# A change to a kernel

A Trainium2 kernel in Tile for eight cores. Each change is traced through the code before it is run; then its result is given, and at the end why.

## The inputs

From the reference program:

~~~python
D_MODEL = 1024
BATCH = 1
SEQ = 2048
DEPTH = 1
HEAD_DIM = 64
FOX_HEADS = 8
DIFF_HEADS = 4
FOX_WIDTH = FOX_HEADS * HEAD_DIM
DIFF_WIDTH = DIFF_HEADS * 2 * HEAD_DIM
MIX_WIDTH = FOX_WIDTH + DIFF_WIDTH
IN_WIDTH = 3 * FOX_WIDTH + FOX_HEADS + 3 * DIFF_WIDTH
D_FF = ((8 * D_MODEL // 3 + 255) // 256) * 256
BLOCK_Q = 128
EPS = 1e-6
kernel_name = "fox_diffattn_hybrid_adaln"
_drawn_inputs = setup_float32
def setup_float32(seed: int = 0) -> dict:
    key = jax.random.key(0)
    ks = jax.random.split(key, 20)
    f32 = jnp.float32
    nrm = lambda k, shape, s: jax.random.normal(k, shape, f32) * s
    d = D_MODEL
    return {
        "x": nrm(ks[0], (BATCH, SEQ, d), 1.0),
        "c": nrm(ks[1], (BATCH, d), 1.0),
        "ln1_g": 1.0 + nrm(ks[2], (DEPTH, d), 0.02),
        "ln2_g": 1.0 + nrm(ks[3], (DEPTH, d), 0.02),
        "w_ada": nrm(ks[4], (DEPTH, d, 6 * d), 0.5 * d ** -0.5),
        "b_ada": nrm(ks[5], (DEPTH, 6 * d), 0.02),
        "w_in": nrm(ks[6], (DEPTH, d, IN_WIDTH), d ** -0.5),
        "b_f": 1.5 + nrm(ks[7], (DEPTH, FOX_HEADS), 0.1),
        "fox_qk_g": 1.0 + nrm(ks[8], (DEPTH, 2, HEAD_DIM), 0.02),
        "diff_qk_g": 1.0 + nrm(ks[9], (DEPTH, 2, HEAD_DIM), 0.02),
        "diff_lam": nrm(ks[10], (DEPTH, 4, HEAD_DIM), 0.1),
        "diff_norm_g": 1.0 + nrm(ks[11], (DEPTH, 2 * HEAD_DIM), 0.02),
        "w_out": nrm(ks[12], (DEPTH, MIX_WIDTH, d), MIX_WIDTH ** -0.5),
        "w_gate": nrm(ks[13], (DEPTH, d, D_FF), d ** -0.5),
        "w_up": nrm(ks[14], (DEPTH, d, D_FF), d ** -0.5),
        "w_down": nrm(ks[15], (DEPTH, D_FF, d), D_FF ** -0.5),
    }
def setup_float32(seed=0):
    import zlib
    import numpy as np
    out = dict(_drawn_inputs(seed))
    spreads = {}
    factors = {'ln1_g': 8.0,
     'ln2_g': 8.0,
     'b_f': 8.0,
     'fox_qk_g': 8.0,
     'diff_qk_g': 8.0,
     'diff_lam': 3.723,
     'diff_norm_g': 26.131}
    for name, (base, spread) in spreads.items():
        noise = np.random.default_rng([zlib.crc32(name.encode()), seed]).standard_normal(out[name].shape)
        drawn = base * np.exp(spread * noise) if base else spread * noise
        out[name] = __import__('jax').numpy.asarray(drawn.astype(out[name].dtype))
    for name, factor in factors.items():
        out[name] = (out[name] * factor).astype(out[name].dtype)
    return out
def setup_inputs():
    return {k: jnp.asarray(v).astype(jnp.bfloat16) for k, v in setup_float32(0).items()}
~~~

## The kernel

This version passes the check below.

~~~python
import numpy as np
import concourse.bass as bass
import concourse.tile as tile
from concourse import mybir
AF = mybir.ActivationFunctionType
ALU = mybir.AluOpType
AX = mybir.AxisListType
BF = mybir.dt.bfloat16
FH = mybir.dt.float16
F32 = mybir.dt.float32
PSUM = bass.MemoryType.PSUM
ALL = [list(range(8))]
D = 1024
S = 2048
NF = 22
EPS = 1e-6
SC = 64.0
NEG = -1.0e30
def input_shard_spec():
    return {}
def kernel(tc, ins, outs):
    nc = tc.nc
    out = outs[0]
    pid = nc.sync.partition_id()
    slopes = np.array([2.0 ** (-2.0 * (r // 2 + 1)) for r in range(8)])
    pidx = np.arange(128)
    tab = np.zeros((8, 128, 18), np.float32)
    for r in range(8):
        for t in range(16):
            tab[r, :, t] = slopes[r] / SC * (128 * t + pidx)
        tab[r, :, 16] = 1.0 if r % 2 == 0 else 0.0
        tab[r, :, 17] = 0.0 if r % 2 == 0 else 1.0
    tabd = nc.inline_tensor(tab, name="percore")
    cst = np.zeros((128, 4, 128), np.float32)
    cst[:, 0] = np.eye(128)
    cst[:, 1] = pidx[:, None] <= pidx[None, :]
    cst[:, 2] = np.where(pidx[:, None] <= pidx[None, :], 0.0, NEG)
    cst[:, 3] = np.where(pidx[None, :] <= pidx[:, None], 0.0, NEG)
    cstd = nc.inline_tensor(cst, name="consts")
    with (
        tc.tile_pool(name="perm", bufs=1) as perm,
        tc.tile_pool(name="psum", bufs=1, space=PSUM) as pp,
        tc.tile_pool(name="dram", bufs=1, space=bass.MemoryType.DRAM) as dram,
    ):
        csf = perm.tile([128, 2, 128], F32, name="csf")
        idf = csf[:, 0, :]
        trif = csf[:, 1, :]
        idb = perm.tile([128, 128], BF, name="idb")
        idh = perm.tile([128, 128], FH, name="idh")
        onesf = perm.tile([128, 128], F32, name="onesf")
        onesb = perm.tile([128, 128], BF, name="onesb")
        pc = perm.tile([128, 18], F32, name="pc")
        nc.vector.memset(onesf[:], 1.0)
        nc.vector.memset(onesb[:], 1.0)
        gate = perm.tile([128, 8, 2816], BF, name="gate")
        wout = perm.tile([128, 8, D], BF, name="wout", tag="wo")
        recv = [perm.tile([128, 8, 192], BF, name=f"recv{g}") for g in range(2)]
        xown = perm.tile([128, 2, D], BF, name="xown")
        x2 = perm.tile([128, 2, D], F32, name="x2")
        g1b = perm.tile([128, D], BF, name="g1b")
        g2b = perm.tile([128, D], BF, name="g2b")
        mod48 = perm.tile([128, 48], F32, name="mod48")
        r16 = perm.tile([128, 16], F32, name="r16")
        a1 = perm.tile([128, 8], F32, name="a1")
        a2 = perm.tile([128, 8], F32, name="a2")
        vecT = perm.tile([128, 65], F32, name="vecT")
        small = perm.tile([128, 64], F32, name="small")
        modrow = perm.tile([4, 128], F32, name="modrow")
        modrow2 = perm.tile([4, 128], F32, name="modrow2")
        gdn = perm.tile([128, 1], F32, name="gdn")
        mhalf = perm.tile([128, 1], F32, name="mhalf")
        nc.vector.memset(mhalf[:], -0.5)
        epsc = perm.tile([128, 1], F32, name="epsc")
        nc.vector.memset(epsc[:], EPS)
        def rstd_ln(dst, ssq, n):
            nc.scalar.activation(dst, ssq, AF.Ln, bias=epsc[:], scale=1.0 / n)
            nc.scalar.activation(dst, dst, AF.Exp, scale=-0.5)
        def rstd_of(dst, ssq, n):
            nc.gpsimd.tensor_scalar(dst, ssq, 1.0 / n, EPS, ALU.mult, ALU.add)
            nc.gpsimd.tensor_tensor(dst, dst, mhalf[:, 0:1].to_broadcast(list(dst.shape)) if len(dst.shape) == 2 else mhalf[:, 0:1].unsqueeze(2).to_broadcast(list(dst.shape)), ALU.pow)
        nc.scalar.preload_act_table_set("natural_log_exp_and_others")
        attp = tc.tile_pool(name="attp", bufs=1)
        att = attp.__enter__()
        earlyp = tc.tile_pool(name="early", bufs=1, side="right")
        early = earlyp.__enter__()
        x0 = ins["x"][0]
        vecc = early.tile([8, 128], BF, name="vecc")
        vec = early.tile([128, 128], BF, name="vec")
        modrecv = early.tile([4, 8, 128], F32, name="modrecv", tag="u", bufs=2)
        modrecv2 = att.tile([4, 8, 128], F32, name="modrecv2")
        cmask = att.tile([128, 512], BF, name="cmask")
        maskT = att.tile([128, 128], BF, name="maskT")
        nc.scalar.dma_start(csf[:], cstd[:, 0:2, :])
        nc.scalar.dma_start(vecc[:], ins["c"][0].rearrange("(a b) -> a b", b=128))
        wada = early.tile([128, 8, 256], BF, name="wada", tag="xT2")
        wsrc = ins["w_ada"][0].rearrange("(k p) n -> p k n", p=128)
        nc.sync.dma_start(wada[:], wsrc[:, :, bass.ds(pid * 256, 256)])
        xst = early.tile([128, 2, D], BF, name="xst", tag="xT1")
        nc.sync.dma_start(xst[:], x0[bass.ds(pid * 256, 256), :].rearrange("(q p) d -> p q d", p=128))
        nc.scalar.dma_start(vec[0:8, :], ins["ln1_g"][0].rearrange("(a b) -> a b", b=128))
        nc.scalar.dma_start(vec[16:64, :], ins["b_ada"][0].rearrange("(a b) -> a b", b=128))
        nc.scalar.dma_start(vec[8:16, :], ins["ln2_g"][0].rearrange("(a b) -> a b", b=128))
        nc.scalar.dma_start(vec[64:65, :], ins["diff_norm_g"][0].unsqueeze(0))
        xn = []
        def loadx(t):
            xt = early.tile([128, D], BF, name=f"xn{t}", tag="xn", bufs=5)
            nc.sync.dma_start(xt[:], x0[128 * t:128 * t + 128, :])
            xn.append(xt)
        for t in range(4):
            loadx(t)
        wraw = early.tile([128, 8, 449], BF, name="wraw")
        w0 = ins["w_in"][0].rearrange("(k p) n -> p k n", p=128)
        for dst, n, off in ((0, 64, pid * 64), (64, 64, pid * 64 + 512), (128, 64, pid * 64 + 1544),
                            (192, 64, pid * 64 + 2056), (256, 1, pid + 1536), (257, 64, pid * 64 + 1024),
                            (321, 128, (pid // 2) * 128 + 2568)):
            nc.sync.dma_start(wraw[:, :, dst:dst + n], w0[:, :, bass.ds(off, n)], allow_slow_non_contiguous=True)
        bfb = early.tile([128, 1], BF, name="bfb")
        nc.sync.dma_start(bfb[:], ins["b_f"][:, bass.ds(pid, 1)].to_broadcast([128, 1]), allow_slow_non_contiguous=True)
        nc.sync.dma_start(pc[:], tabd[bass.ds(pid, 1), :, :].rearrange("a p c -> (a p) c"))
        gqt = early.tile([4, 64], BF, name="gqt")
        nc.sync.dma_start(gqt[0:2, :], ins["fox_qk_g"][0])
        nc.sync.dma_start(gqt[2:4, :], ins["diff_qk_g"][0])
        lamb = early.tile([128, 4, 64], BF, name="lamb")
        nc.sync.dma_start(lamb[:], ins["diff_lam"][:].to_broadcast([128, 4, 64]))
        csl = early.tile([128, 2, 128], F32, name="csl")
        nc.sync.dma_start(csl[:], cstd[:, 2:4, :])
        wadb = early.tile([128, 8, 512], BF, name="wadb", tag="xT3")
        for t in range(4, 16):
            loadx(t)
            if t == 7:
                nc.sync.dma_start(wadb[:], wsrc[:, :, bass.ds(pid * 512 + 2048, 512)])
        nc.vector.tensor_copy(idb[:], idf)
        nc.vector.tensor_copy(idh[:], idf)
        xv = x0.rearrange("(g a s p) d -> g a s p d", g=2, a=8, s=8)
        for g in range(2):
            nc.sync.dma_start(
                xown[:, g, :],
                xv[g][:, bass.ds(pid, 1), :, :].rearrange("a s p d -> a (s p) d"),
            )
        nc.sync.dma_start(wout[:], ins["w_out"][0].rearrange("(k p) n -> p k n", p=128))
        gsrc = ins["w_gate"][0].rearrange("(k p) n -> p k n", p=128)
        for k in range(8):
            nc.sync.dma_start(gate[:, k, :], gsrc[:, k, :])
        xT = {}
        def xtrans(t):
            c, q = divmod(t, 4)
            if q == 0:
                xT[c] = early.tile([128, 8, 512], BF, name=f"xT{c}", tag=f"xT{c}")
            ps = pp.tile([128, 8, 128], BF, name="psx", tag=("s1", "s2")[t % 2], bufs=2)
            for k in range(8):
                nc.tensor.transpose(ps[:, k, :], xn[t][:, 128 * k:128 * k + 128], idb[:])
            if t >= 4 or t % 2 == 1:
                nc.scalar.copy(xT[c][:, :, 128 * q:128 * q + 128], ps[:])
            else:
                nc.vector.tensor_copy(xT[c][:, :, 128 * q:128 * q + 128], ps[:])
        psc = pp.tile([128, 8], BF, name="psc", tag="tp")
        nc.tensor.transpose(psc[:], vecc[:], idb[0:8, 0:8])
        cT = small[:, 24:32]
        nc.vector.tensor_copy(cT, psc[:])
        nc.vector.tensor_scalar(small[:, 0:8], cT, -1.0, 80.0, ALU.mult, ALU.min)
        nc.scalar.activation(small[:, 0:8], small[:, 0:8], AF.Exp)
        nc.vector.tensor_scalar(small[:, 0:8], small[:, 0:8], 1.0, None, ALU.add)
        nc.vector.reciprocal(small[:, 8:16], small[:, 0:8])
        condh = perm.tile([128, 8], FH, name="condh")
        nc.vector.tensor_tensor(condh[:], cT, small[:, 8:16], ALU.mult)
        for t in range(4):
            xtrans(t)
        psm = pp.tile([128, 8], F32, name="psm", tag="u")
        for j in range(2):
            for k in range(8):
                nc.tensor.matmul(psm[:, j:j + 1], wada[:, k, 128 * j:128 * j + 128], condh[:, k:k + 1],
                                 start=(k == 0), stop=(k == 7))
        junk = early.tile([128, 2, D], BF, name="junk", tag="wp")
        ss = small[:, 16:18]
        nc.vector.tensor_tensor_reduce(junk[:, 0, :], xst[:, 0, :], xst[:, 0, :], 1.0, 0.0, ALU.mult, ALU.add, ss[:, 0:1])
        nc.scalar.activation(junk[:, 1, :], xst[:, 1, :], AF.Square, accum_out=ss[:, 1:2])
        pay = perm.tile([128, 4], F32, name="pay")
        rstd_ln(pay[:, 2:4], ss, D)
        nc.vector.tensor_copy(pay[:, 0:2], psm[:, 0:2])
        psr = pp.tile([4, 128], F32, name="psr", tag="tp")
        nc.tensor.transpose(psr[:], pay[:], idf)
        nc.vector.tensor_copy(modrow[:], psr[:])
        with tc.collective(replica_groups=ALL, shared_outs=[modrecv[:]], sems=1) as cc:
            inc = cc.remote_dma_broadcast_einops(modrecv[:], modrow[:], remote_sem=cc.sems[0], repeat="R p f -> S p R f")
            cc.wait_inc(cc.sems[0], inc, acquire=[modrecv[:]])
        psv = pp.tile([128, 80], BF, name="psv", tag="tp")
        nc.tensor.transpose(psv[:, 0:65], vec[0:65, :], idb[0:65, 0:65])
        nc.vector.tensor_copy(vecT[:], psv[:, 0:65])
        psb = pp.tile([128, 8, 4], F32, name="psb", tag="tp")
        for r in range(8):
            nc.tensor.transpose(psb[:, r, :], modrecv[:, r, :], csf[0:4, 0, 0:4])
        nc.vector.tensor_tensor(mod48[:, 0:16].rearrange("p (r j) -> p r j", j=2), psb[:, :, 0:2],
                                vecT[:, 16:32].rearrange("p (r j) -> p r j", j=2), ALU.add)
        nc.vector.tensor_copy(r16[:].rearrange("p (r j) -> p r j", j=2), psb[:, :, 2:4])
        nc.vector.scalar_tensor_tensor(a1[:], mod48[:, 8:16], 1.0, vecT[:, 0:8], ALU.add, ALU.mult)
        wp = early.tile([128, 8, 449], FH, name="wp", tag="wp")
        for k in range(8):
            nc.vector.tensor_scalar(wp[:, k, :], wraw[:, k, :], a1[:, k:k + 1], None, ALU.mult)
        shb = early.tile([128, 8, 128], FH, name="shb")
        nc.vector.tensor_copy(shb[:], mod48[:, 0:8].unsqueeze(2).to_broadcast([128, 8, 128]))
        bbc = early.tile([128, 449], F32, name="bbc")
        def bias():
            psbias = pp.tile([128, 449], F32, name="psbias", tag="tp")
            for k in range(8):
                nc.tensor.matmul(psbias[:], shb[:, k, :], wraw[:, k, :], start=(k == 0), stop=(k == 7))
            nc.vector.tensor_copy(bbc[:], psbias[:])
            nc.vector.tensor_tensor(bbc[:, 256:257], bbc[:, 256:257], bfb[:], ALU.add)
        psg = pp.tile([64, 4], BF, name="psg", tag="tp")
        nc.tensor.transpose(psg[:], gqt[:], idb[0:4, 0:4])
        gk = perm.tile([128, 2], F32, name="gk")
        gt4 = perm.tile([64, 4], F32, name="gt4")
        nc.vector.tensor_copy(gt4[:], psg[:])
        nc.vector.memset(gk[:], 1.0)
        for i in range(2):
            nc.vector.scalar_tensor_tensor(gk[0:64, i:i + 1], gt4[:, 2 * i:2 * i + 1], 0.125,
                                           gt4[:, 2 * i + 1:2 * i + 2], ALU.mult, ALU.mult)
        lprod = early.tile([128, 2, 64], F32, name="lprod")
        lsum = early.tile([128, 2], F32, name="lsum")
        sj = perm.tile([128, 1], F32, name="sj")
        lv = lamb[:].rearrange("p (a b) f -> p a b f", b=2)
        nc.vector.tensor_tensor(lprod[:], lv[:, :, 0, :], lv[:, :, 1, :], ALU.mult)
        nc.vector.tensor_reduce(lsum[:], lprod[:], axis=AX.X, op=ALU.add)
        nc.scalar.activation(lsum[:], lsum[:], AF.Exp)
        nc.vector.tensor_tensor(sj[:], lsum[:, 1:2], lsum[:, 0:1], ALU.subtract)
        nc.vector.tensor_scalar(sj[:], sj[:], -0.2, None, ALU.add)
        nc.vector.scalar_tensor_tensor(sj[:], sj[:], pc[:, 17:18], pc[:, 16:17], ALU.mult, ALU.add)
        nc.vector.memset(cmask[:, 0:384], 0.0)
        nc.vector.tensor_copy(cmask[:, 384:512], csl[:, 1, :])
        nc.vector.tensor_copy(maskT[:], csl[:, 0, :])
        V = att.tile([128, 16, 194], BF, name="V")
        nc.gpsimd.memset(V[:, :, 0:1], 1.0)
        nc.gpsimd.memset(V[:, :, 193:194], 1.0)
        stg = [early.tile([128, 4, 4, 128], FH, name=f"stg{i}") for i in range(2)]
        mst = [att.tile([128, 4, 128], FH, name=f"mst{i}") for i in range(2)]
        for i in range(2):
            nc.gpsimd.memset(stg[i][:, :, :, 64:128], 0.0)
            nc.gpsimd.memset(stg[i][:, :, 0, 64:66], SC)
            nc.gpsimd.memset(stg[i][:, :, 2, 64:65], SC)
            nc.gpsimd.memset(stg[i][:, :, 1, 96:97], SC)
            nc.gpsimd.memset(stg[i][:, :, 3, 96:97], SC)
            nc.gpsimd.memset(mst[i][:], 0.0)
        Q, K = [], []
        for c in range(4):
            Q.append(att.tile([128, 2, 512], FH, name=f"Q{c}"))
            K.append(att.tile([128, 2, 512], FH, name=f"K{c}"))
        carry = att.tile([128, 5], F32, name="carry")
        nc.vector.memset(carry[:, 0:1], 0.0)
        def inproj(c):
            u = early.tile([128, 4, 257], F32, name="u", tag="u", bufs=2)
            ssq = early.tile([128, 4, 4], F32, name="ssq", tag="ssq", bufs=2)
            for q in range(4):
                t = 4 * c + q
                ps = pp.tile([128, 449], F32, name="psu", tag=("u", "po0", "po1")[t % 3])
                for k in range(8):
                    nc.tensor.matmul(ps[:], xT[c][:, k, 128 * q:128 * q + 128], wp[:, k, :], start=(k == 0), stop=(k == 7))
                    if k == 3:
                        yield 4 * 449
                if c == 0 and q == 0:
                    bias()
                nc.vector.scalar_tensor_tensor(u[:, q, :], ps[:, 0:257], r16[:, t:t + 1], bbc[:, 0:257], ALU.mult, ALU.add)
                nc.vector.scalar_tensor_tensor(V[:, t, 1:193], ps[:, 257:449], r16[:, t:t + 1], bbc[:, 257:449], ALU.mult, ALU.add)
                sq = early.tile([128, 4, 64], F32, name="sq", tag="sq", bufs=2)
                nc.scalar.activation(sq[:], u[:, q, 0:256].rearrange("p (a b) -> p a b", b=64), AF.Square)
                nc.vector.tensor_reduce(ssq[:, q, :], sq[:], axis=AX.X, op=ALU.add)
                yield 4 * 449
            rs = early.tile([128, 4, 4], F32, name="rs", tag="rs", bufs=2)
            rstd_ln(rs[:], ssq[:], 64)
            az = early.tile([128, 4], F32, name="az", tag="az", bufs=2)
            lf = early.tile([128, 4], F32, name="lf", tag="lf", bufs=2)
            zf = u[:, :, 256]
            nc.vector.scalar_tensor_tensor(az[:], zf, -1.0, zf, ALU.mult, ALU.min)
            nc.scalar.activation(az[:], az[:], AF.Exp)
            nc.scalar.activation(az[:], az[:], AF.Ln, bias=1.0)
            nc.vector.scalar_tensor_tensor(lf[:], zf, 0.0, az[:], ALU.min, ALU.subtract)
            lfs[c] = lf
            nc.gpsimd.tensor_copy(lfp[c][:, 0:1], carry[:, c:c + 1])
            for q in range(4):
                dst = lfp[c][:, q + 1:q + 2] if q < 3 else carry[:, c + 1:c + 2]
                nc.gpsimd.tensor_tensor(dst, lfp[c][:, q:q + 1], lf[:, q:q + 1], ALU.add)
            st = stg[c % 2]
            nc.gpsimd.tensor_copy(st[:, :, 3, 64], pc[:, 4 * c:4 * c + 4])
            for q in range(4):
                eng = nc.gpsimd if q % 2 == 0 else nc.vector
                eng.tensor_tensor(st[:, q, :, 0:64], u[:, q, 0:256].rearrange("p (a b) -> p a b", b=64),
                                  rs[:, q, :].unsqueeze(2).to_broadcast([128, 4, 64]), ALU.mult)
        lfs = {}
        lfp = [early.tile([128, 4], F32, name=f"lfp{c}") for c in range(4)]
        def qkt(c):
            st, lf = stg[c % 2], lfs[c]
            pscum = pp.tile([128, 4], F32, name="pscum", tag="tp")
            nc.tensor.matmul(pscum[:], trif, lf[:], start=True, stop=False)
            nc.tensor.matmul(pscum[:], onesf[:], lfp[c][:], start=False, stop=True)
            nc.vector.tensor_scalar(st[:, :, 1, 64], pscum[:], -1.0 / SC, None, ALU.mult)
            nc.vector.scalar_tensor_tensor(st[:, :, 1, 65], pscum[:], -1.0 / SC, st[:, :, 1, 64], ALU.mult, ALU.subtract)
            yield 1024
            for base, dst, tg in ((0, Q, "tp"), (1, K, "s2")):
                ps = pp.tile([128, 2, 512], FH, name="psq", tag=tg, bufs=(1 if tg == "tp" else 2))
                for m in range(2):
                    for q in range(4):
                        nc.tensor.transpose(ps[:, m, 128 * q:128 * q + 128], st[:, q, base + 2 * m, :], idh[:])
                    if dst is K:
                        nc.scalar.activation(K[c][:, m, :], ps[:, m, :], AF.Copy, scale=gk[:, m:m + 1])
                    yield 512
                if dst is Q:
                    nc.vector.tensor_copy(Q[c][:], ps[:])
        def pass1(c):
            pm = att.tile([128, 2, 4, 4], F32, name="pm", tag="pm", bufs=2)
            for m in range(2):
                for q in range(4):
                    for kc in range(c + 1):
                        n = 512 if kc < c else 128 * (q + 1)
                        ps = pp.tile([128, 512], F32, name="ps1", tag="s1", bufs=2)
                        nc.tensor.matmul(ps[:, 0:n], Q[c][:, m, 128 * q:128 * q + 128], K[kc][:, m, 0:n], start=True, stop=True)
                        if kc < c:
                            nc.vector.tensor_reduce(pm[:, m, q, kc:kc + 1], ps[:], axis=AX.X, op=ALU.max)
                        else:
                            jk = att.tile([128, 512], BF, name="jk", tag="jk", bufs=1)
                            nc.vector.tensor_tensor_reduce(jk[:, 0:n], ps[:, 0:n], cmask[:, 512 - n:512], 1.0, NEG, ALU.add, ALU.max, pm[:, m, q, kc:kc + 1])
                        yield n
            yield 1024
            mx = att.tile([128, 2, 4], F32, name="mx", tag="mx", bufs=2)
            nc.vector.tensor_reduce(mx[:], pm[:, :, :, 0:c + 1], axis=AX.X, op=ALU.max)
            ms = mst[c % 2]
            for m, col in ((0, 96), (1, 32)):
                nc.vector.tensor_scalar(ms[:, :, col], mx[:, m, :], -1.0 / SC, None, ALU.mult)
            yield 1024
            ps = pp.tile([128, 512], FH, name="psmx", tag="tp")
            for q in range(4):
                nc.tensor.transpose(ps[:, 128 * q:128 * q + 128], ms[:, q, :], idh[:])
            nc.vector.tensor_copy(Q[c][96:97, 0, :], ps[96:97, :])
            nc.scalar.copy(Q[c][96:97, 1, :], ps[32:33, :])
            yield 512
        def pass2(c):
            po = [pp.tile([128, 512], F32, name=f"po{i}", tag=f"po{i}") for i in range(2)]
            fox = [po[1][:, 129 + 65 * q:129 + 65 * q + 65] for q in range(4)]
            dif = [po[0][:, 129 * q:129 * q + 129] for q in range(3)] + [po[1][:, 0:129]]
            started = [False, False]
            nk = 4 * c + 4
            def pv(m, kt, q0, pt):
                for q in range(q0, 4):
                    if m == 0:
                        o, b, rhs = fox[q], 1, V[:, kt, 0:65]
                    else:
                        o, b, rhs = dif[q], (0 if q < 3 else 1), V[:, kt, 65:194]
                    nc.tensor.matmul(o, pt[:, 128 * (q - q0):128 * (q - q0) + 128], rhs, start=not started[b],
                                     stop=(kt == 4 * c + q), skip_group_check=True)
                    started[b] = True
                return (4 - q0) * (65 if m == 0 else 129)
            pend = []
            for m in (0, 1):
                for kt in range(nk):
                    q0 = max(0, kt - 4 * c)
                    n = 512 - 128 * q0
                    ps = pp.tile([128, 512], F32, name="ps2", tag="s2", bufs=2)
                    kc, ki = divmod(kt, 4)
                    nc.tensor.matmul(ps[:, 0:n], K[kc][:, m, 128 * ki:128 * ki + 128], Q[c][:, m, 128 * q0:512], start=True, stop=(kt < 4 * c))
                    if kt >= 4 * c:
                        nc.tensor.matmul(ps[:, 0:128], idb[:], maskT[:], start=False, stop=True)
                    pt = att.tile([128, 512], BF, name="pt", tag="pt", bufs=4)
                    nc.scalar.activation(pt[:, 0:n], ps[:, 0:n], AF.Exp)
                    pend.append((m, kt, q0, pt))
                    yield n
                    if len(pend) > 2:
                        yield pv(*pend.pop(0))
            while pend:
                yield pv(*pend.pop(0))
            at = att.tile([128, 4, 192], BF, name="at", tag="at", bufs=2)
            ri = att.tile([128, 8], F32, name="ri", tag="ri", bufs=2)
            fx = po[1][:, 129:389].rearrange("p (q e) -> p q e", e=65)
            d3 = po[0][:, 0:387].rearrange("p (q e) -> p q e", e=129)
            nc.vector.reciprocal(ri[:, 0:4], fx[:, :, 0])
            nc.vector.reciprocal(ri[:, 4:7], d3[:, :, 128])
            nc.vector.reciprocal(ri[:, 7:8], po[1][:, 128:129])
            nc.vector.tensor_scalar(ri[:, 4:8], ri[:, 4:8], sj[:], None, ALU.mult)
            nc.vector.tensor_tensor(at[:, :, 0:64], fx[:, :, 1:65], ri[:, 0:4].unsqueeze(2).to_broadcast([128, 4, 64]), ALU.mult)
            nc.vector.tensor_tensor(at[:, 0:3, 64:192], d3[:, :, 0:128], ri[:, 4:7].unsqueeze(2).to_broadcast([128, 3, 128]), ALU.mult)
            nc.vector.tensor_scalar(at[:, 3, 64:192], po[1][:, 0:128], ri[:, 7:8], None, ALU.mult)
            rv = recv[c // 2][64 * (c % 2):64 * (c % 2) + 64, :, :]
            with tc.collective(replica_groups=ALL, shared_outs=[rv], sems=1) as cc:
                inc = cc.remote_dma_broadcast_einops(rv, at[:], remote_sem=cc.sems[0], rearrange="R (S pl) q c -> S (q pl) R c")
                cc.wait_inc(cc.sems[0], inc, acquire=[rv])
            yield 0
        def xtr(c):
            for t in range(4 * c, 4 * c + 4):
                xtrans(t)
                yield 1024
        def mods2a():
            psm2 = pp.tile([128, 8], F32, name="psm2", tag="tp")
            for j in range(4):
                for k in range(8):
                    nc.tensor.matmul(psm2[:, j:j + 1], wadb[:, k, 128 * j:128 * j + 128], condh[:, k:k + 1],
                                     start=(k == 0), stop=(k == 7))
            pay2 = perm.tile([128, 4], F32, name="pay2")
            nc.vector.tensor_copy(pay2[:], psm2[:, 0:4])
            yield 512
            psr2 = pp.tile([4, 128], F32, name="psr2", tag="tp")
            nc.tensor.transpose(psr2[:], pay2[:], idf)
            nc.vector.tensor_copy(modrow2[:], psr2[:])
            yield 512
        def chain(*gs):
            for g in gs:
                yield from g
        T_IN = 4 * 8 * 449
        T_QK = 1024 + 2048
        T_X = 4096
        def tot1(c):
            return 8 * 512 * c + 2 * 1280 + 512 + 2048
        def tot2(c):
            return (8 * c) * 512 + 2 * 1280 + (16 * c + 10) * 194
        def merge(*streams):
            live = [[0, tot, g, a, b] for g, tot, a, b in streams]
            while live:
                s = min(live, key=lambda e: e[3] + (e[4] - e[3]) * e[0] / e[1])
                try:
                    s[0] += next(s[2])
                except StopIteration:
                    live.remove(s)
        msched = tc.manual_schedule(engines={mybir.EngineType.PE})
        msched.__enter__()
        merge((inproj(0), T_IN, 0, 1), (xtr(1), T_X, 0.2, 1))
        merge((inproj(1), T_IN, 0, 1), (xtr(2), T_X, 0, 0.9), (qkt(0), T_QK, 0.45, 1))
        merge((inproj(2), T_IN, 0, 1), (xtr(3), T_X, 0.4, 1), (chain(qkt(1)), T_QK, 0.45, 1), (pass1(0), tot1(0), 0, 0.6), (mods2a(), 1024, 0.1, 0.3))
        with tc.collective(replica_groups=ALL, shared_outs=[modrecv2[:]], sems=1) as cc:
            inc = cc.remote_dma_broadcast_einops(modrecv2[:], modrow2[:], remote_sem=cc.sems[0], repeat="R p f -> S p R f")
            cc.wait_inc(cc.sems[0], inc, acquire=[modrecv2[:]])
        merge((inproj(3), T_IN, 0, 0.8), (qkt(2), T_QK, 0.3, 0.7), (pass1(1), tot1(1), 0, 1))
        merge((pass2(0), tot2(0), 0, 0.3), (qkt(3), T_QK, 0.3, 0.6), (pass1(2), tot1(2), 0, 1))
        earlyp.__exit__(None, None, None)
        latep = tc.tile_pool(name="late", bufs=1, side="right", reuse_waits="tile")
        late = latep.__enter__()
        up = late.tile([128, 8, 2816], BF, name="up")
        usrc = ins["w_up"][0].rearrange("(k p) n -> p k n", p=128)
        for k in range(8):
            nc.sync.dma_start(up[:, k, :], usrc[:, k, :])
        def mods2():
            psb = pp.tile([128, 8, 4], F32, name="psb2", tag="tp")
            for r in range(8):
                nc.tensor.transpose(psb[:, r, :], modrecv2[:, r, :], csf[0:4, 0, 0:4])
            nc.vector.tensor_tensor(mod48[:, 16:48].rearrange("p (r j) -> p r j", j=4), psb[:],
                                    vecT[:, 32:64].rearrange("p (r j) -> p r j", j=4), ALU.add)
            nc.vector.scalar_tensor_tensor(a2[:], mod48[:, 32:40], 1.0, vecT[:, 8:16], ALU.add, ALU.mult)
            nc.vector.tensor_scalar(gdn[:], vecT[:, 64:65], 0.8, None, ALU.mult)
            yield 512
            for dst, base, f in ((g1b, 16, 1.0), (g2b, 40, 0.5)):
                for h in range(2):
                    dg = late.tile([128, 4, 128], BF, name="dg", tag="dg", bufs=2)
                    psd = pp.tile([128, 512], F32, name="psd", tag="u")
                    for i in range(4):
                        nc.vector.tensor_scalar(dg[:, i, :], idb[:], mod48[:, base + 4 * h + i:base + 4 * h + i + 1], f, ALU.mult, ALU.mult)
                    nc.tensor.matmul(psd[:], onesb[:], dg[:].rearrange("p a b -> p (a b)"), start=True, stop=True)
                    nc.scalar.copy(dst[:, 512 * h:512 * h + 512], psd[:])
                    yield 512
        h2T = [None, None]
        def outproj(g):
            rv = recv[g][:].rearrange("p (h j) c -> p h j c", j=2)
            dsum = late.tile([128, 4, 128], F32, name="dsum", tag="dsum", bufs=1)
            nc.vector.tensor_tensor(dsum[:], rv[:, :, 0, 64:192], rv[:, :, 1, 64:192], ALU.add)
            dsq = late.tile([128, 4, 128], F32, name="dsq", tag="yt", bufs=2)
            nc.scalar.activation(dsq[:], dsum[:], AF.Square)
            s4 = late.tile([128, 4], F32, name="s4", tag="s4", bufs=2)
            nc.vector.tensor_reduce(s4[:], dsq[:], axis=AX.X, op=ALU.add)
            rstd_of(s4[:], s4[:], 128)
            dn = late.tile([128, 4, 128], BF, name="dn", tag="dn", bufs=1)
            nc.vector.tensor_tensor(dn[:], dsum[:], s4[:].unsqueeze(2).to_broadcast([128, 4, 128]), ALU.mult)
            yield 1024
            ps = pp.tile([128, 8, 128], BF, name="psmt", tag="tp")
            fo = late.tile([128, 4, 128], BF, name="fo", tag="fo", bufs=1)
            nc.gpsimd.tensor_copy(fo[:].rearrange("p a (j c) -> p a j c", j=2), rv[:, :, :, 0:64])
            for k in range(4):
                nc.tensor.transpose(ps[:, k, :], fo[:, k, :], idb[:])
            for k in range(4):
                nc.tensor.transpose(ps[:, 4 + k, :], dn[:, k, :], idb[:])
            yield 1024
            mixT = late.tile([128, 8, 128], BF, name="mixT", tag="mh", bufs=1)
            nc.vector.tensor_copy(mixT[:, 0:4, :], ps[:, 0:4, :])
            nc.vector.tensor_scalar(mixT[:, 4:8, :], ps[:, 4:8, :], gdn[:], None, ALU.mult)
            for h in range(2):
                po = pp.tile([128, 512], F32, name="pso", tag=("u" if g == 0 else f"po{h}"))
                for k in range(8):
                    nc.tensor.matmul(po[:], mixT[:, k, :], wout[:, k, 512 * h:512 * h + 512], start=(k == 0), stop=(k == 7))
                    yield 512
                hs = slice(512 * h, 512 * h + 512)
                nc.vector.tensor_tensor(x2[:, g, hs], po[:], g1b[:, hs], ALU.mult)
                nc.vector.tensor_tensor(x2[:, g, hs], x2[:, g, hs], xown[:, g, hs], ALU.add)
            s1 = late.tile([128, 1], F32, name="s1", tag="s1t", bufs=2)
            hn = late.tile([128, D], BF, name="hn", tag="mh", bufs=1)
            nc.scalar.activation(hn[:], x2[:, g, :], AF.Square, accum_out=s1[:])
            rstd_of(s1[:], s1[:], D)
            nc.scalar.activation(hn[:], x2[:, g, :], AF.Copy, scale=s1[:])
            yield 4096
            ps = pp.tile([128, 8, 128], BF, name="psht", tag="tp")
            for k in range(8):
                nc.tensor.transpose(ps[:, k, :], hn[:, 128 * k:128 * k + 128], idb[:])
            ht = late.tile([128, 8, 128], BF, name=f"h2T{g}")
            for k in range(8):
                nc.vector.tensor_scalar(ht[:, k, :], ps[:, k, :], a2[:, k:k + 1], mod48[:, 24 + k:25 + k], ALU.mult, ALU.add)
            h2T[g] = ht
            yield 1024
        T_O = 1024 + 1024 + 8192 + 4096 + 1024
        acts = [None, None]
        ntile = [0]
        def gateup(g, tags, lo, hi):
            if lo == 0:
                acts[g] = late.tile([128, NF, 128], BF, name=f"actT{g}")
            actT = acts[g]
            for f0 in range(lo, hi, 2):
                tg = tags[ntile[0] % len(tags)]
                ntile[0] += 1
                ps = pp.tile([128, 4, 128], F32, name="pgu", tag=tg, bufs=(2 if tg in ("s1", "s2") else 1))
                for w, b in ((gate, 0), (up, 2)):
                    for i in range(2):
                        f = f0 + i
                        for k in range(8):
                            nc.tensor.matmul(ps[:, b + i, :], w[:, k, 128 * f:128 * f + 128], h2T[g][:, k, :], start=(k == 0), stop=(k == 7))
                        yield 1024
                sl = late.tile([128, 2, 128], F32, name="sl", tag="sl", bufs=3)
                nc.scalar.activation(sl[:], ps[:, 0:2, :], AF.Tanh, scale=0.5)
                nc.vector.scalar_tensor_tensor(sl[:], sl[:], 1.0, ps[:, 0:2, :], ALU.add, ALU.mult)
                nc.vector.tensor_tensor(actT[:, f0:f0 + 2, :], sl[:], ps[:, 2:4, :], ALU.mult)
        GU = 4096 // 2
        merge((pass2(1), tot2(1), 0, 1))
        merge((pass2(2), tot2(2), 0, 1), (pass1(3), tot1(3), 0, 0.9), (mods2(), 512 * 5, 0, 0.3), (outproj(0), T_O, 0.4, 1))
        merge((pass2(3), tot2(3), 0, 1), (gateup(0, ("u", "s1", "s1"), 0, 12), 12 * GU, 0.1, 1))
        attp.__exit__(None, None, None)
        late2p = tc.tile_pool(name="late2", bufs=1, reuse_waits="tile")
        late2 = late2p.__enter__()
        down = late2.tile([128, NF, D], BF, name="down")
        dsrc = ins["w_down"][0].rearrange("(f p) n -> p f n", p=128)
        for f in range(0, NF, 2):
            nc.sync.dma_start(down[:, f:f + 2, :], dsrc[:, f:f + 2, :])
        def downp(g):
            actT = acts[g]
            og8g = perm.tile([128, 2, 8, 512], BF, name=f"og8{g}", tag="wo")
            for h in range(2):
                py = pp.tile([128, 512], F32, name="py", tag=f"po{h}")
                for f in range(NF):
                    nc.tensor.matmul(py[:], actT[:, f, :], down[:, f, 512 * h:512 * h + 512], start=(f == 0), stop=(f == NF - 1))
                    yield 512
                hs = slice(512 * h, 512 * h + 512)
                og = late.tile([128, 512], BF, name="og", tag="og", bufs=2)
                yt = late.tile([128, 512], F32, name="yt", tag="yt", bufs=2)
                nc.vector.tensor_tensor(yt[:], py[:], g2b[:, hs], ALU.mult)
                nc.vector.tensor_tensor(og[:], yt[:], x2[:, g, hs], ALU.add)
                og8 = og8g[:, h]
                with tc.collective(replica_groups=ALL, shared_outs=[og8], sems=1) as cc:
                    inc = cc.remote_dma_broadcast_einops(og8, og[:], remote_sem=cc.sems[0], repeat="R p f -> S p R f")
                    cc.wait_inc(cc.sems[0], inc, acquire=[og8])
                ov = out[0].rearrange("(g a s p) d -> g a p s d", g=2, a=8, s=8)
                for a in range(8):
                    nc.sync.dma_start(ov[g, a][:, :, hs], og8[16 * a:16 * a + 16, :, :])
        merge((gateup(0, ("u", "s1", "s1"), 12, NF), 10 * GU, 0, 0.9), (outproj(1), T_O, 0.5, 1))
        merge((downp(0), 22528, 0, 1))
        merge((gateup(1, ("u", "s1", "s1", "s2", "s2"), 0, NF), NF * GU, 0, 1))
        merge((downp(1), 22528, 0, 1))
        msched.__exit__(None, None, None)
        late2p.__exit__(None, None, None)
        latep.__exit__(None, None, None)
~~~

## The check

Each version is built for the chip and then run in the instruction-level simulator with its race detector on. The run must end, and the outputs must be finite and agree with the reference within bounds. A version can fail by a data race, a semaphore race, a deadlock, NaN or inf, wrong values, a read of memory that it has not written, or a refusal by the build. The simulator fills memory that was never written with NaN and refuses most reads of bytes that still belong to an earlier tile. Tile gives a tile its slot at its first write; tiles of one tag take their slots in the order in which the code first writes them, while other ready work may be reordered; a deadlock over slots is found when the kernel is built. The race detector takes semaphore waits and drains, with what follows from them, as order. Queue order serves between TensorE's matmuls and transposes, except in the row-tile case below; on another engine it does not order a compute instruction's write after an earlier compute instruction's read, whatever the distance. It also counts as data races, when nothing orders them, two engines on one PSUM bank and 32-partition quadrant, reads included; two matmuls from different row tiles of one tiling mode into one bank and quadrant; and two Pool instructions in which different Q7 cores both read or both write the same 16 partitions, the cores being counted from each operand's start partition. A wait on an engine's compute instruction covers its earlier compute instructions. Most reads of SBUF or PSUM bytes last written under another tensor's name are refused, padding included.

## Change 1, to the kernel above

~~~diff
--- before.py
+++ after.py
@@ -146,7 +146,7 @@
             c, q = divmod(t, 4)
             if q == 0:
                 xT[c] = early.tile([128, 8, 512], BF, name=f"xT{c}", tag=f"xT{c}")
-            ps = pp.tile([128, 8, 128], BF, name="psx", tag=("s1", "s2")[t % 2], bufs=2)
+            ps = pp.tile([128, 8, 128], BF, name="psx", tag="s", bufs=4)
             for k in range(8):
                 nc.tensor.transpose(ps[:, k, :], xn[t][:, 128 * k:128 * k + 128], idb[:])
             if t >= 4 or t % 2 == 1:
@@ -253,16 +253,18 @@
                 ps = pp.tile([128, 449], F32, name="psu", tag=("u", "po0", "po1")[t % 3])
                 for k in range(8):
                     nc.tensor.matmul(ps[:], xT[c][:, k, 128 * q:128 * q + 128], wp[:, k, :], start=(k == 0), stop=(k == 7))
-                    if k == 3:
-                        yield 4 * 449
+                    if k % 2 == 1 and k < 7:
+                        yield 2 * 449
                 if c == 0 and q == 0:
                     bias()
                 nc.vector.scalar_tensor_tensor(u[:, q, :], ps[:, 0:257], r16[:, t:t + 1], bbc[:, 0:257], ALU.mult, ALU.add)
-                nc.vector.scalar_tensor_tensor(V[:, t, 1:193], ps[:, 257:449], r16[:, t:t + 1], bbc[:, 257:449], ALU.mult, ALU.add)
+                vt = early.tile([128, 192], F32, name="vt", tag="vt", bufs=2)
+                nc.scalar.activation(vt[:], ps[:, 257:449], AF.Copy, scale=r16[:, t:t + 1])
+                nc.gpsimd.tensor_tensor(V[:, t, 1:193], vt[:], bbc[:, 257:449], ALU.add)
                 sq = early.tile([128, 4, 64], F32, name="sq", tag="sq", bufs=2)
                 nc.scalar.activation(sq[:], u[:, q, 0:256].rearrange("p (a b) -> p a b", b=64), AF.Square)
                 nc.vector.tensor_reduce(ssq[:, q, :], sq[:], axis=AX.X, op=ALU.add)
-                yield 4 * 449
+                yield 2 * 449
             rs = early.tile([128, 4, 4], F32, name="rs", tag="rs", bufs=2)
             rstd_ln(rs[:], ssq[:], 64)
             az = early.tile([128, 4], F32, name="az", tag="az", bufs=2)
@@ -293,8 +295,8 @@
             nc.vector.tensor_scalar(st[:, :, 1, 64], pscum[:], -1.0 / SC, None, ALU.mult)
             nc.vector.scalar_tensor_tensor(st[:, :, 1, 65], pscum[:], -1.0 / SC, st[:, :, 1, 64], ALU.mult, ALU.subtract)
             yield 1024
-            for base, dst, tg in ((0, Q, "tp"), (1, K, "s2")):
-                ps = pp.tile([128, 2, 512], FH, name="psq", tag=tg, bufs=(1 if tg == "tp" else 2))
+            for base, dst, tg in ((0, Q, "tp"), (1, K, "s")):
+                ps = pp.tile([128, 2, 512], FH, name="psq", tag=tg, bufs=(1 if tg == "tp" else 4))
                 for m in range(2):
                     for q in range(4):
                         nc.tensor.transpose(ps[:, m, 128 * q:128 * q + 128], st[:, q, base + 2 * m, :], idh[:])
@@ -309,7 +311,7 @@
                 for q in range(4):
                     for kc in range(c + 1):
                         n = 512 if kc < c else 128 * (q + 1)
-                        ps = pp.tile([128, 512], F32, name="ps1", tag="s1", bufs=2)
+                        ps = pp.tile([128, 512], F32, name="ps1", tag="s", bufs=4)
                         nc.tensor.matmul(ps[:, 0:n], Q[c][:, m, 128 * q:128 * q + 128], K[kc][:, m, 0:n], start=True, stop=True)
                         if kc < c:
                             nc.vector.tensor_reduce(pm[:, m, q, kc:kc + 1], ps[:], axis=AX.X, op=ALU.max)
@@ -351,7 +353,7 @@
                 for kt in range(nk):
                     q0 = max(0, kt - 4 * c)
                     n = 512 - 128 * q0
-                    ps = pp.tile([128, 512], F32, name="ps2", tag="s2", bufs=2)
+                    ps = pp.tile([128, 512], F32, name="ps2", tag="s", bufs=4)
                     kc, ki = divmod(kt, 4)
                     nc.tensor.matmul(ps[:, 0:n], K[kc][:, m, 128 * ki:128 * ki + 128], Q[c][:, m, 128 * q0:512], start=True, stop=(kt < 4 * c))
                     if kt >= 4 * c:
@@ -397,6 +399,24 @@
             nc.tensor.transpose(psr2[:], pay2[:], idf)
             nc.vector.tensor_copy(modrow2[:], psr2[:])
             yield 512
+        def mods2():
+            psb = pp.tile([128, 8, 4], F32, name="psb2", tag="tp")
+            for r in range(8):
+                nc.tensor.transpose(psb[:, r, :], modrecv2[:, r, :], csf[0:4, 0, 0:4])
+            nc.vector.tensor_tensor(mod48[:, 16:48].rearrange("p (r j) -> p r j", j=4), psb[:],
+                                    vecT[:, 32:64].rearrange("p (r j) -> p r j", j=4), ALU.add)
+            nc.vector.scalar_tensor_tensor(a2[:], mod48[:, 32:40], 1.0, vecT[:, 8:16], ALU.add, ALU.mult)
+            nc.vector.tensor_scalar(gdn[:], vecT[:, 64:65], 0.8, None, ALU.mult)
+            yield 512
+            for dst, base, f in ((g1b, 16, 1.0), (g2b, 40, 0.5)):
+                for h in range(2):
+                    dg = att.tile([128, 4, 128], BF, name="dg", tag="pt", bufs=4)
+                    psd = pp.tile([128, 512], F32, name="psd", tag="s", bufs=4)
+                    for i in range(4):
+                        nc.vector.tensor_scalar(dg[:, i, :], idb[:], mod48[:, base + 4 * h + i:base + 4 * h + i + 1], f, ALU.mult, ALU.mult)
+                    nc.tensor.matmul(psd[:], onesb[:], dg[:].rearrange("p a b -> p (a b)"), start=True, stop=True)
+                    nc.scalar.copy(dst[:, 512 * h:512 * h + 512], psd[:])
+                    yield 512
         def chain(*gs):
             for g in gs:
                 yield from g
@@ -424,7 +444,7 @@
             inc = cc.remote_dma_broadcast_einops(modrecv2[:], modrow2[:], remote_sem=cc.sems[0], repeat="R p f -> S p R f")
             cc.wait_inc(cc.sems[0], inc, acquire=[modrecv2[:]])
         merge((inproj(3), T_IN, 0, 0.8), (qkt(2), T_QK, 0.3, 0.7), (pass1(1), tot1(1), 0, 1))
-        merge((pass2(0), tot2(0), 0, 0.3), (qkt(3), T_QK, 0.3, 0.6), (pass1(2), tot1(2), 0, 1))
+        merge((chain(pass2(0), pass2(1)), tot2(0) + tot2(1), 0, 1), (qkt(3), T_QK, 0.25, 0.6), (pass1(2), tot1(2), 0, 0.9))
         earlyp.__exit__(None, None, None)
         latep = tc.tile_pool(name="late", bufs=1, side="right", reuse_waits="tile")
         late = latep.__enter__()
@@ -432,24 +452,6 @@
         usrc = ins["w_up"][0].rearrange("(k p) n -> p k n", p=128)
         for k in range(8):
             nc.sync.dma_start(up[:, k, :], usrc[:, k, :])
-        def mods2():
-            psb = pp.tile([128, 8, 4], F32, name="psb2", tag="tp")
-            for r in range(8):
-                nc.tensor.transpose(psb[:, r, :], modrecv2[:, r, :], csf[0:4, 0, 0:4])
-            nc.vector.tensor_tensor(mod48[:, 16:48].rearrange("p (r j) -> p r j", j=4), psb[:],
-                                    vecT[:, 32:64].rearrange("p (r j) -> p r j", j=4), ALU.add)
-            nc.vector.scalar_tensor_tensor(a2[:], mod48[:, 32:40], 1.0, vecT[:, 8:16], ALU.add, ALU.mult)
-            nc.vector.tensor_scalar(gdn[:], vecT[:, 64:65], 0.8, None, ALU.mult)
-            yield 512
-            for dst, base, f in ((g1b, 16, 1.0), (g2b, 40, 0.5)):
-                for h in range(2):
-                    dg = late.tile([128, 4, 128], BF, name="dg", tag="dg", bufs=2)
-                    psd = pp.tile([128, 512], F32, name="psd", tag="u")
-                    for i in range(4):
-                        nc.vector.tensor_scalar(dg[:, i, :], idb[:], mod48[:, base + 4 * h + i:base + 4 * h + i + 1], f, ALU.mult, ALU.mult)
-                    nc.tensor.matmul(psd[:], onesb[:], dg[:].rearrange("p a b -> p (a b)"), start=True, stop=True)
-                    nc.scalar.copy(dst[:, 512 * h:512 * h + 512], psd[:])
-                    yield 512
         h2T = [None, None]
         def outproj(g):
             rv = recv[g][:].rearrange("p (h j) c -> p h j c", j=2)
@@ -506,7 +508,7 @@
             for f0 in range(lo, hi, 2):
                 tg = tags[ntile[0] % len(tags)]
                 ntile[0] += 1
-                ps = pp.tile([128, 4, 128], F32, name="pgu", tag=tg, bufs=(2 if tg in ("s1", "s2") else 1))
+                ps = pp.tile([128, 4, 128], F32, name="pgu", tag=tg, bufs=(4 if tg == "s" else 1))
                 for w, b in ((gate, 0), (up, 2)):
                     for i in range(2):
                         f = f0 + i
@@ -518,9 +520,8 @@
                 nc.vector.scalar_tensor_tensor(sl[:], sl[:], 1.0, ps[:, 0:2, :], ALU.add, ALU.mult)
                 nc.vector.tensor_tensor(actT[:, f0:f0 + 2, :], sl[:], ps[:, 2:4, :], ALU.mult)
         GU = 4096 // 2
-        merge((pass2(1), tot2(1), 0, 1))
-        merge((pass2(2), tot2(2), 0, 1), (pass1(3), tot1(3), 0, 0.9), (mods2(), 512 * 5, 0, 0.3), (outproj(0), T_O, 0.4, 1))
-        merge((pass2(3), tot2(3), 0, 1), (gateup(0, ("u", "s1", "s1"), 0, 12), 12 * GU, 0.1, 1))
+        merge((pass2(2), tot2(2), 0, 1), (pass1(3), tot1(3), 0, 0.9))
+        merge((pass2(3), tot2(3), 0, 1), (mods2(), 512 * 5, 0.0, 0.2), (chain(outproj(0), gateup(0, ("u", "s", "s"), 0, 4)), T_O + 4 * GU, 0, 1))
         attp.__exit__(None, None, None)
         late2p = tc.tile_pool(name="late2", bufs=1, reuse_waits="tile")
         late2 = late2p.__enter__()
@@ -548,9 +549,9 @@
                 ov = out[0].rearrange("(g a s p) d -> g a p s d", g=2, a=8, s=8)
                 for a in range(8):
                     nc.sync.dma_start(ov[g, a][:, :, hs], og8[16 * a:16 * a + 16, :, :])
-        merge((gateup(0, ("u", "s1", "s1"), 12, NF), 10 * GU, 0, 0.9), (outproj(1), T_O, 0.5, 1))
+        merge((gateup(0, ("u", "s", "s"), 4, NF), 18 * GU, 0, 0.95), (outproj(1), T_O, 0.5, 1))
         merge((downp(0), 22528, 0, 1))
-        merge((gateup(1, ("u", "s1", "s1", "s2", "s2"), 0, NF), NF * GU, 0, 1))
+        merge((gateup(1, ("u", "s", "s", "s", "s"), 0, NF), NF * GU, 0, 1))
         merge((downp(1), 22528, 0, 1))
         msched.__exit__(None, None, None)
         late2p.__exit__(None, None, None)
~~~

### Trace

1. The diff, in order.
- `xtrans`: tag `s`, bufs 4, replaces `s1`/`s2` with 2 each.
- `inproj`: yields after k=1, 3, 5. The V write becomes a ScalarE scaled copy into new `vt` (early, 2 bufs), then a Pool add.
- `qkt` K transposes, `ps1` and `ps2`: tag `s`.
- `mods2` moves up. `dg` comes from `att` tag `pt`, `psd` from `s`.
- Merges: pass2(0) and pass2(1) are chained beside qkt(3) and pass1(2); mods2 and outproj(0) move to the pass2(3) merge.
- `gateup`: tag `s`, splits 0–4 and 4–22.

2. PSUM banks. Before: s1×2, s2×2, tp, u, po0, po1 = 8. After: s×4 and the same four = 8. Every `s` tile is at most one bank: psq 2·512·2 = 2048 B, psx 8·128·2 = 2048 B, pgu 4·128·4 = 2048 B.

3. inproj budget. Three yields of 898 plus a last 898 give 3592 = 8·449, so four q give T_IN.

4. The V write. ScalarE Copy with scale `r16[:, t:t + 1]` and no bias reads PSUM, which it may. Pool then reads `vt` and `bbc`, both SBUF fp32, so its PSUM ban is not touched. `bbc` is traced first: `bias()` runs at c=0, q=0 before these lines. Columns 0 and 193 of V come from Pool memsets, and 1:193 from the add, 192 wide like `vt`. The Pool operands all start at partition 0 with 128 rows, so each core stays on its own 16 partitions.
Could ScalarE and VectorE read one psu bank at once? The Trainium skill says such reads collide. Tile orders same-bank pairs of two engines within a tensor, and here both reads are of the one tensor `ps`.

5. SBUF space, per partition, padded to 32 B.
- perm: gate 45056, wout 16384, x2 8192, recv 6144, xown 4096, g1b+g2b 4096, the rest 4576: 88544.
- att: Q and K 16384, V 6208, modrecv2 4096, pt 4096, at 3072, mst 2048, cmask and jk 2048, the rest 672: 38624.
- early: xT 32768, xn 10240, u 8256, stg 8192, wraw and wp 14400, shb 2048, sq 2048, bbc 1824, csl 1024, the rest 2240, sum 83040; `vt` adds 1536: 84576.
Total 211744. The Trainium skill gives about 208 KiB usable, so about 1 KiB remains. The old tail (perm 88544, down 45056, late 75904+2048) already took 211552 and built. Thin, but it fits.

6. Does outproj(0) read mods2's results before they are written in trace order? In the pass2(3) merge the totals are 26100, 2560 (0 to 0.2) and 23552. All start at 0: pass2 goes to 0.0196, mods2 (second in the list) writes mod48, a2, gdn and goes to 0.04, then the chain goes to 0.0435. pass2 reaches 0.0392, then 0.0588; mods2 writes g1b half 0 (to 0.08); chain does its transposes (to 0.087); mods2 writes g1b half 1 (to 0.12). Only afterwards does the chain read `gdn`, and g1b is read eight matmuls later. g2b is complete by 0.2; downp reads it much later. `modrecv2` and `dg` live in att, which exits after this merge.

7. Slots of `s` under fixed PE order. The K psq is held over a yield between m=0 and m=1. In the qkt(3) merge, K m=0 runs at 0.4833 and m=1 at 0.5417. pass1(2) has steps at 7552 and 7808 of 13312 (×0.9) inside that gap: two tiles. The pass2 chain has starts at 7840 (kt5) and 8484 (kt6) of 16200: two more. Four `s` tiles thus begin while psq is open. If slots rotated strictly, the fourth would wait for psq, whose m=1 transposes come later on PE: a deadlock. Tile is described as taking slots from a free pool, so the fourth takes any of three slots, whose readers (reduce or exp) need no later PE work beyond pv already ahead in order. A last-trip analogue: gateup(0) f0=2 holds an `s` slot over its yields beside pass2(3); again one held, three free.

8. `dg` on tag `pt`, 1024 B as pt. pass2 keeps at most three tiles in `pend`; dg is the fourth, and its matmul follows at once in the same step. The next kt comes after a pv pop, so a slot is free. Closed, given the free pool.

9. Tag `tp`, one slot, for qkt's Q tile held across a yield. In the qkt(3) merge it is open from 0.3667 through the copy around 0.4833; pass1(2)'s psmx comes at 12800·0.9/13312 = 0.865. In the qkt(2) merge the open range ends near 0.567 and psmx is at 0.944. In the qkt(1) merge psmx at 0.54 precedes the Q tile at 0.633. In the last attention merge mods2's psb2 is read in its own step. No overlap.

10. Remaining order. pass2(1) needs Q[1] row 96, written by pass1(1) one merge earlier, and V through t=7. pass2(2) follows pass1(2), pass2(3) follows pass1(3). po0/po1: inproj(3) ended before the chain. `recv[0]` is complete before outproj(0). gateup: 2·4096 = 4·GU and 9·4096 = 18·GU; h2T[0] is set by outproj(0) ahead in the chain; `acts[0]` is made at lo=0. The collectives keep one semaphore each with the same wait. late only loses `dg`.

11. Weighing. No certain fault is found. The riskiest access is the fourth `s` tile opened while psq is half written; it rests on "allocate slots from free pool". The space margin comes second. The forecast is a pass, with a build-time deadlock as the likeliest failure.

Verdict before the run: it passes the check (chance of passing: 77 in 100).

### Result

The version passed the check.

## Why change 1 passed

A near version deadlocked:

~~~text
concourse.bass_interp.DeadlockException: Deadlock detected!
Tile psd_1845 (needed by I-1850, InstMatmult from kernel.py::417) is waiting for a slot of tag 'u' of pool 'psum' (bufs=1); all of that tag's slots are held by pso_1829.
If the tiles on a line above must be live at the same time, raise bufs= for their tag or give some of them another tag.
Core 0, ins I-1851, InstTensorCopy from kernel.py::418 deadlocked waiting for instruction I-1850, InstMatmult from kernel.py::417 to complete in instruction I-1851
Core 0, ins I-1853, InstMatmult from kernel.py::358 deadlocked waiting for instruction I-1850, InstMatmult from kernel.py::417 to start in instruction I-1853
[cut]
~~~

From that version to this one:

~~~diff
--- before.py
+++ after.py
@@ -412,5 +412,5 @@
                 for h in range(2):
                     dg = att.tile([128, 4, 128], BF, name="dg", tag="pt", bufs=4)
-                    psd = pp.tile([128, 512], F32, name="psd", tag="u")
+                    psd = pp.tile([128, 512], F32, name="psd", tag="s", bufs=4)
                     for i in range(4):
                         nc.vector.tensor_scalar(dg[:, i, :], idb[:], mod48[:, base + 4 * h + i:base + 4 * h + i + 1], f, ALU.mult, ALU.mult)
~~~

The weakest place is the new merge in which `mods2()` (0 to 0.2) runs beside `outproj(0)` (from 0). `outproj(0)` opens `pso` on the single-slot tag `u` and yields after each of its eight matmuls. PE order is fixed by `manual_schedule`.

By hand, chain opens `pso` at 0.087 and issues its second matmul at 0.1087. At 0.12 `mods2` asks for its third `psd`, the first half of `g2b`, with six `pso` matmuls still to come on PE.

With `psd` on `u` that is a cycle: `psd` waits for `pso`'s slot, and `pso` cannot finish behind it on PE. The near version's message says so: `psd_1845` waits for tag `u`, "held by pso_1829". I-1851, likely `nc.scalar.copy`, waits for I-1850, and a later `InstMatmult`, I-1853, queues behind it.

The only differing line, `tag="s", bufs=4`, removes the cycle. `psd` is filled and copied out in one step, and `s` has slots whose release needs no later PE work. The rule comes from the message, with fixed PE order from the code.

The kernel before the change also had `psd` on `u`; there `(mods2(), 512 * 5, 0, 0.3), (outproj(0), T_O, 0.4, 1)` kept the two apart.

On a chip. No chip run of this version is shown, and a pass in the simulator leaves that open.

The trace in hindsight. The forecast was right. It leaned on steps 7 and 8, the shared `s` slots and `dg` on `pt`; the near version has both as well, so they are not what parts the two runs. Recounts agree: 211744 bytes with about 1 KiB left, totals 26100, 2560 and 23552, and four `s` tiles starting while `psq` is open.

The trace did not walk tag `u` between `psd` and `pso`, the place where the near version locked. Step 6 follows `mods2` against the chain only for data, and step 9 treats only `tp`. Steps 7 and 8 rested on slots coming from a free pool; the pass agrees with that and settles the doubt for this build. It also settles the space margin of step 5.

To carry over. When two generators that were kept apart in time are merged side by side under a fixed PE order, list each single-slot PSUM tag that one holds across a yield. Then check that the other opens no tile of that tag between the holder's first matmul and its last.
